# A change to a kernel

A Trainium2 kernel in raw Bass. Each change is traced through the code before it is run; then its result is given, and at the end why.

## The inputs

From the reference program:

~~~python
D_MODEL = 2048
BATCH = 1
SEQ = 512
DEPTH = 1
GRID_W = 64
HEAD_DIM = 128
MIX_WIDTH = D_MODEL
NA_WIDTH = MIX_WIDTH // 2
DA_WIDTH = MIX_WIDTH - NA_WIDTH
NA_HEADS = NA_WIDTH // HEAD_DIM
DA_HEADS = DA_WIDTH // HEAD_DIM
DA_QK_DIM = HEAD_DIM // 2
NA_WIN_ROWS_MAX = 8
NA_WIN_COLS = 16
T5_BUCKETS = 32
T5_MAX_DIST = 128
D_FF = -(-8 * D_MODEL // (3 * 256)) * 256
Q_BLOCK = 128
EPS = 1e-6
PROJ_WIDTH = 3 * NA_WIDTH + 2 * DA_HEADS * 2 * DA_QK_DIM + DA_WIDTH
kernel_name = "hybrid_na_diffattn_adaln_block"
_drawn_inputs = setup_inputs
def setup_inputs(seed: int = 0) -> dict:
    key = jax.random.key(seed)
    ks = jax.random.split(key, 20)
    f32 = jnp.float32
    D = D_MODEL
    nrm = lambda k, shape, s: jax.random.normal(k, shape, f32) * s
    return {
        "x": nrm(ks[0], (BATCH, SEQ, D), 1.0),
        "c": nrm(ks[1], (BATCH, D), 1.0),
        "w_ada": nrm(ks[2], (DEPTH, D, 6 * D), 0.5 * D ** -0.5),
        "b_ada": nrm(ks[3], (DEPTH, 6 * D), 0.01),
        "norm1_g": 1.0 + nrm(ks[4], (DEPTH, D), 0.02),
        "w_in": nrm(ks[5], (DEPTH, D, PROJ_WIDTH), D ** -0.5),
        "na_rpb": nrm(ks[6], (DEPTH, NA_HEADS, 2 * NA_WIN_ROWS_MAX - 1, 2 * NA_WIN_COLS - 1), 0.5),
        "na_out_g": 1.0 + nrm(ks[7], (DEPTH, NA_WIDTH), 0.02),
        "da_lambda": nrm(ks[8], (DEPTH, 4, DA_QK_DIM), 0.1),
        "da_subln_g": 1.0 + nrm(ks[9], (DEPTH, HEAD_DIM), 0.02),
        "t5_table": nrm(ks[10], (T5_BUCKETS, DA_HEADS), 0.5),
        "w_out": nrm(ks[11], (DEPTH, MIX_WIDTH, D), MIX_WIDTH ** -0.5),
        "norm2_g": 1.0 + nrm(ks[12], (DEPTH, D), 0.02),
        "w_gate": nrm(ks[13], (DEPTH, D, D_FF), D ** -0.5),
        "w_up": nrm(ks[14], (DEPTH, D, D_FF), D ** -0.5),
        "w_down": nrm(ks[15], (DEPTH, D_FF, D), D_FF ** -0.5),
        "final_g": 1.0 + nrm(ks[16], (D,), 0.02),
    }
def setup_inputs(seed=0):
    import zlib
    import numpy as np
    out = dict(_drawn_inputs(seed))
    spreads = {}
    factors = {'b_ada': 3.978,
     'norm1_g': 8.0,
     'na_out_g': 8.0,
     'da_lambda': 5.745,
     'da_subln_g': 8.0,
     't5_table': 2.825,
     'norm2_g': 8.0,
     'final_g': 2.906}
    for name, (base, spread) in spreads.items():
        noise = np.random.default_rng([zlib.crc32(name.encode()), seed]).standard_normal(out[name].shape)
        drawn = base * np.exp(spread * noise) if base else spread * noise
        out[name] = __import__('jax').numpy.asarray(drawn.astype(out[name].dtype))
    for name, factor in factors.items():
        out[name] = (out[name] * factor).astype(out[name].dtype)
    return out
~~~

## The kernel

This version passes the check below. Parts that the changes do not touch are left out, as marked.

~~~python
import math
from contextlib import ExitStack
import numpy as np
import concourse.bass as bass
from concourse import mybir
from concourse.alu_op_type import AluOpType as ALU
F32 = mybir.dt.float32
F32R = mybir.dt.float32r
ACT = mybir.ActivationFunctionType
AX = mybir.AxisListType
P = 128
D = 2048
S = 512
KT = D // P
QB = S // P
NH = 16
NAH = 8
GW = 64
WIN = 16
RR, RC = 15, 31
GR = S // GW
TC = GW // QB
SUB = 8
SW = SUB * GR
NSUB = GW // SUB
# ... lines 26 to 28 left out
FF = 5632
FT = FF // P
CH = 4
FC = FT // CH
HALF = KT // 2
PW = HALF * P
DK = (6, 5)
HS = S // 2
NPL = 4
FS = FT - NPL
NF = 7
# ... lines 40 to 45 left out
BW = 2 * (NAH - 1) * GW
RAW_A, RAW_B = 6, 4
FIRST = 2
KA, KB = 8, 5
# ... lines 50 to 55 left out
ADA_O = 72
MIX_POOL = 12
MLP0 = WO0 + 2 * KT
STR0 = MLP0 + 4 * NPL
# ... lines 60 to 65 stand in the diff
    b = np.where(n < 8, n, np.minimum(large, 15))
    return [int(np.argmax(b == t)) for t in range(16)] + [S]
def layer(nc, x, c, w_ada, b_ada, norm1_g, w_first, w_in, rpb, na_g, lam_p, sub_g, t5, w_out, norm2_g, w_gu, w_down,
          final_g, out):
    ctx = ExitStack()
    with ctx:
        def sb(name, cols, dt=F32, parts=P):
            return ctx.enter_context(nc.sbuf_tensor(name, [parts, cols], dt))
        def sem(name):
            return ctx.enter_context(nc.semaphore(name))
# ... lines 76 to 83 stand in the diff
        W_lo = sb("W_lo", 2 * PW, F32R)
        raw_at = (nc.sbuf_base + 31) // 32 * 32
        raw = sb("raw", RAW_A * PW)
        W2_hi = nc.alloc_sbuf_tensor_at("W2_hi", [P, PW], F32R, offset=raw_at + RAW_B * PW * 4)
        W2_lo = nc.alloc_sbuf_tensor_at("W2_lo", [P, PW], F32R, offset=raw_at + (RAW_B + 1) * PW * 4)
        sq_at = (nc.sbuf_base + 31) // 32 * 32
# ... lines 90 to 108 left out
        sb("line_pad", (-((nc.sbuf_base + 31) // 32 * 32) % LINE) // 4 or 16)
        overlay = (nc.sbuf_base + 31) // 32 * 32
        assert overlay % LINE == 0 and x_at % LINE == 0
        att = sb("att", 8192)
        q_lo, k_lo = sb("q_lo", S, F32R), sb("k_lo", S, F32R)
# ... lines 114 to 131 stand in the diff
        PT = [[split_att[:, S * (2 * i + w):S * (2 * i + w + 1)] for w in range(2)] for i in range(2)]
        q_hi, k_hi, V_hi = [split_att[:, S * i:S * (i + 1)] for i in (4, 5, 6)]
        vT = att[:, 13 * S:14 * S]
        V_low = nc.alloc_sbuf_tensor_at("V_low", [P, S], F32R, offset=x_at + (KT - 1) * S * 4)
# ... lines 136 to 140 left out
        first = [att[:, 1024 * s:1024 * s + 1024] for s in range(8)]
        mod_rows = [att[:, 2048 * s:2048 * s + 2048] for s in range(4)]
        sq1 = [sq[:, 0:S], sq[:, S:2 * S], gate, ftile]
        key_stage = [adar[:, S * s:S * s + S] for s in range(4)]
        key_land = raw[:, RAW_B * PW:RAW_B * PW + S]
        rpb_d = nc.dram_tensor("rpb_d", [2 * PAD + NAH * RR * RC], F32, kind="Internal")
# ... lines 147 to 154 stand in the diff
        key_banks = (Pb[1], Pb[0], Sb[0], Sb[1], Tb[0], Tb[1], Ob, Mb)
        c_banks = (Sb[0], Sb[1], Tb[0], Tb[1])
        raw_in = [sem(f"raw_in{i}") for i in range(RAW_A)]
        hi_done, lo_done = sem("hi_done"), sem("lo_done")
        used = sem("used")
# ... lines 160 to 192 left out
        na_scaled = sem("na_scaled")
        mix_hi, mix_ready, mix_ready_p = sem("mix_hi"), sem("mix_ready"), sem("mix_ready_p")
        x_new = sem("x_new")
        t_made, h2_hi = sem("t_made"), sem("h2_hi")
# ... lines 197 to 204 stand in the diff
        y_made, y_out = sem("y_made"), sem("y_out")
        def blocks(ap):
            return ap.rearrange("p (q t) -> p q t", t=P)
        def w_parts(slot):
            if slot < 2:
                return W_hi[:, slot * PW:slot * PW + PW], W_lo[:, slot * PW:slot * PW + PW]
            return W2_hi[:, :], W2_lo[:, :]
        def form_parts(slot):
            if slot < 2:
                hi, lo = w_parts(slot)
                return hi.rearrange("p (k c) -> p k c", c=HS), lo.rearrange("p (k c) -> p k c", c=HS)
            c0 = (slot - 3) * 4 * S
            return [h[:, c0:c0 + 4 * S].rearrange("p (k c) -> p k c", c=S)[:, :, HS:S] for h in (H_hi, H_lo)]
        def raw_part(slot):
# ... lines 219 to 232 stand in the diff
            return (hi, lo, full), k
        def f_home(t):
            triple, k = f_place(t)
# ... lines 236 to 247 left out
        def down_cols(q, by_row):
            return DK[down_piece(q, by_row)[0] % 2] * P
        def landings(slot, group):
            return 16 * group + 16 * (3, 3, 4, 4, 1 - NK, 1 - NK)[slot]
# ... lines 252 to 254 left out
        LATE_SLOTS = (2, 3, 0, 1)
# ... lines 256 to 265 left out
        def wait_before(eng, passed, what, value):
            eng.wait_ge(what, value)
# ... lines 268 to 296 left out
        def _(sp):
            def load(slot, src, cols):
                sp.dma_start(raw[:, slot * PW:slot * PW + cols], src).then_inc(raw_in[slot], 16)
            def load_head(p, w, each):
                piece = w + 2 * (each == 4 and w >= 2)
                if isinstance(p, int) and p < FIRST:
                    half, c0 = piece % 2, (3 * p + piece // 2) * P
# ... lines 304 to 355 left out
            def load_na_bias(a):
                for r in range(GR):
                    src = bass.AP(rpb_d, PAD + r * RC - SUB, [[RR * RC, NAH], [1, TC], [RC, GR], [1, 4 * SUB]])
# ... lines 359 to 399 left out
            for w in range(RAW_B):
                sp.wait_ge(lo_done, 6 * (NH - 1) + w + 1)
                load(w, w_out[PAIR_SRC[w]], PW)
            for j in range(4):
                sp.wait_ge(lo_done, WO0 + j + 1)
# ... lines 405 to 412 left out
            with sp.Fori(1, KT // 2 - 1) as i:
                for v in range(AO):
                    if v < 4:
                        sp.wait_ge(lo_done, 4 * i + (WO0 + v + 1))
# ... lines 417 to 419 left out
            for j in range(4):
                sp.wait_ge(lo_done, MLP0 - 4 + j + 1)
                load(j, w_gu[PAIR_SRC[j]], PW)
            with sp.Fori(1, NPL) as f:
                for j in range(4):
                    sp.wait_ge(lo_done, 4 * f + (MLP0 + j - 3))
                    load(j, w_gu[bass.ds(4 * f + j, 1)].rearrange("a p n -> (a p) n"), PW)
            def load_form(f, slot):
                load(slot, w_gu[bass.ds(4 * f + slot, 1)].rearrange("a p n -> (a p) n"), PW)
            for slot, j in ((0, 0), (2, 2), (3, 3), (1, 1)):
# ... lines 430 to 442 stand in the diff
                row = 2 * i + ((2 * c + p // 2) * KT + b)
# ... lines 444 to 454 stand in the diff
                sp.wait_ge(lo_done, down_no(0, 0, q - 3))
                load_down(0, 0, q)
            def load_pair(c, i, by_row=False):
                for q in range(8):
                    sp.wait_ge(lo_done, down_no(c, i, q - 3))
                    load_down(c, i, q, by_row)
# ... lines 461 to 470 left out
        def _(pe):
            def tile(bank, w, j, src_hi, src_lo, k, start, stop):
                wh, wl = w[0][:, j * P:j * P + P], w[1][:, j * P:j * P + P]
                xh, xl = src_hi[:, k * S:k * S + S], src_lo[:, k * S:k * S + S]
# ... lines 475 to 477 left out
            def piece(n, slot, bank, src_hi, src_lo, kts, last_k, between=()):
                pe.wait_ge(lo_done, n + 1)
                for j, k in enumerate(kts):
                    if j in between:
                        between[j]()
                    mm = tile(bank, w_parts(slot), j, src_hi, src_lo, k, k == 0, k == last_k)
                mm.then_inc(used, 1)
            def pair(n, banks, ready, between1=(), between2=()):
                for order, slots, n1, between in ((PAIR1, (0, 2), n, between1), (PAIR2, (1, 2), n + 2, between2)):
                    seen = set()
                    for i, (b, k) in enumerate(order):
                        if i in between:
                            between[i]()
                        if b not in seen:
                            pe.wait_ge(lo_done, n1 + b + 1)
# ... lines 493 to 495 left out
                        mm = tile(banks[b], w_parts(slots[b]), k % HALF, H_hi, H_lo, k, k == 0, k == KT - 1)
                        if k % HALF == HALF - 1:
                            mm.then_inc(used, 1)
            def half_kts(h):
                return range(HALF * h, HALF * h + HALF)
            def scores(a, kind, q):
# ... lines 502 to 507 left out
                for m in range(maps):
# ... lines 509 to 512 left out
                    cols = slice(q * P, q * P + P)
# ... lines 514 to 537 left out
            def weigh_na(a, g):
# ... lines 539 to 543 left out
                def part(v, out, c0, first=False, last=False):
# ... lines 545 to 651 left out
            pe.matmul(Mb[:, :], ones[:, :], rstd[:, :], start=False, stop=True).then_inc(sq_summed, 1)
# ... lines 653 to 655 left out
            for k in range(KT):
                pe.wait_ge(lo_done, k + 1)
                pe.wait_ge(h_ready, k + 1)
                for b in range(KA):
                    mm = tile(key_banks[b], w_parts(k % 2), b, H_hi, H_lo, k, k == 0, k == KT - 1)
                mm.then_inc(used, 1)
# ... lines 662 to 666 left out
            for h in range(2):
                head_piece(0, h, 4, {j: lambda k=k: pe.wait_ge(h_shifted, k + 1) for j, k in enumerate(half_kts(h))})
# ... lines 669 to 681 left out
            last = NH - 1
# ... lines 683 to 693 left out
            with pe.Fori(1, KT // 2) as i:
                for b in range(2):
                    m = 2 * i + b
                    pe.wait_ge(x_new, m - 1)
                    for h in range(2):
                        piece(2 * m + (WO0 + h), h, Tb[b], H_hi, H_lo, half_kts(h), KT - 1)
            col_sum(1)
            pair(MLP0, Pb, lambda k: pe.wait_ge(mlp_ready, k + 1))
            with pe.Fori(1, NPL) as f:
                for g in range(2):
                    pe.wait_ge(f_made if g else gated, f)
                    for h in range(2):
# ... lines 706 to 742 stand in the diff
            def down_pair(c, i, banks, banks_free, f_wait=False, by_row=False):
                for q in range(8):
                    p, b = down_piece(q, by_row)
                    if p == 0:
                        banks_free(b)
                    t0 = FD * c + (0, DK[0], FC, FC + DK[0])[p]
                    n = down_no(c, i, q)
                    pe.wait_ge(lo_done, n + 1)
                    wh, wl = w_parts(q % 2)
                    for j in range(DK[p % 2]):
                        t = t0 + j
                        if f_wait and b == 0:
                            pe.wait_ge(f_ready, t + 1)
                        hi, lo = wh[:, j * P:j * P + P], wl[:, j * P:j * P + P]
                        xh, xl, _ = f_home(t)
                        pe.matmul(banks[b][:, :], hi, xh, start=(p == 0 and j == 0), stop=False)
                        pe.matmul(banks[b][:, :], hi, xl, start=False, stop=False)
                        mm = pe.matmul(banks[b][:, :], lo, xh, start=False, stop=(p == 3 and j == DK[1] - 1))
# ... lines 761 to 768 stand in the diff
            with pe.Fori(1, HALF // 2) as j:
                two_pairs(0, j)
            two_pairs(1, 0, f_wait=True)
            with pe.Fori(1, HALF // 2 - 1) as j:
# ... lines 773 to 776 left out
        def _(act):
            def split(n, slot, raw_slot, count, cols=PW, slot_free=2):
                act.wait_ge(raw_in[raw_slot], count)
                if slot_free:
                    act.wait_ge(used, n + (1 - slot_free))
                act.activation(w_parts(slot)[0][:, 0:cols], raw[:, raw_slot * PW:raw_slot * PW + cols],
                               ACT.Copy).then_inc(hi_done, 1)
# ... lines 784 to 793 left out
            def take_out(p, w, each, views, what, scale):
                act.wait_ge(used, piece_no(p, w, each) + 1)
                act.activation(*views, ACT.Copy, scale=scale).then_inc(what, 1)
            def take_q(p, each, kind):
                take_out(p, 1, each, q_views(kind, q_hi, Pb[0][:, :]), q_high, -q_scale(kind))
            def take_v4(p, kind):
                if kind == "na":
                    last = NSUB - 1
                    dst, src = key_subs(vT, False), key_subs(Pb[1][:, :], True)
                    act.wait_ge(used, piece_no(p, 3, 4) + 1)
                    act.activation(dst[:, 0], src[:, last], ACT.Copy).then_inc(v_part, 1)
# ... lines 805 to 807 left out
            def take_turned_na(a, g):
# ... lines 809 to 811 left out
                act.activation(PN_hi[:, g * S:g * S + S], Tb[g][:, :], ACT.Copy).then_inc(t_high, 2)
            def take_turned(a, k):
# ... lines 814 to 816 left out
                act.activation(PT[k % 2][0], Tb[k % 2][:, :], ACT.Copy).then_inc(t_high, 1)
            def take_v_high(a):
                act.wait_ge(v_turned, a + 1)
                act.activation(V_hi, Mb[:, :], ACT.Copy).then_inc(v_high, 1)
# ... lines 821 to 1001 left out
            last = NH - 1
            def split_out(i, j, slot=None, slot_free=2):
                if j == 4:
                    i, j = i + 1, 0
                split(4 * i + (WO0 + j), j % 2 if slot is None else slot, j, landings(j, i + NH),
                      slot_free=slot_free)
# ... lines 1008 to 1040 left out
                    split_out(KT // 2, 3, 2)
            def split_gu(f, j, slot_free=2):
                split(MLP0 + 4 * f + j, j % 2, j, landings(j, f + GRP0), slot_free=slot_free)
            def t_high_half(u):
# ... lines 1045 to 1057 stand in the diff
            for f in range(1, NPL):
                for j in range(1, 4):
                    split_gu(f, j)
                    if 3 * f - 4 + j < HALF:
                        t_high_half(3 * f - 4 + j)
                act.wait_ge(used, MLP0 + 4 * f + 2)
                act.wait_ge(f_made, f)
                act.activation(gate, Pb[0][:, :], ACT.Silu).then_inc(gated, 1)
# ... lines 1066 to 1097 stand in the diff
                    f_landed(act, t)
                    hi, _, full = f_home(t)
                    act.activation(hi, full, ACT.Copy).then_inc(f_hi, 1)
            def split_down(c, i, q, by_row=False, slot_free=2):
                if isinstance(q, int) and q == 8:
# ... lines 1103 to 1114 stand in the diff
                split_down(0, 0, q)
                f_high(*ts)
            for q in range(1, 9):
                split_down(0, 1, q)
                if q <= 28 - FD:
                    f_high(FD + q - 1)
            def down_pair(c, i, by_row=False, end=9):
                for q in range(1, end):
                    split_down(c, i, q, by_row)
# ... lines 1124 to 1135 left out
        def _(dve):
            def split(n, slot, raw_slot, cols=PW):
                dve.wait_ge(hi_done, n + 1)
                hi, lo = w_parts(slot)
                dve.tensor_tensor(lo[:, 0:cols], raw[:, raw_slot * PW:raw_slot * PW + cols], hi[:, 0:cols].bitcast(F32),
                                  ALU.subtract).then_inc(lo_done, 1)
            def split_head(p, w, each):
                split(piece_no(p, w, each), w % 2, w)
            def dot(wt, acc, count_sem):
                half = acc % 2
# ... lines 1146 to 1504 left out
            def out_pair(i):
# ... lines 1506 to 1539 left out
                dve.tensor_copy(modp[:, bass.ds(AO * i + (64 + ADA_O - AO), AO)], st[:, 0:AO]).then_inc(kept, 1)
# ... lines 1541 to 1571 left out
            def split_gu(f, j):
                split(MLP0 + 4 * f + j, j % 2, j)
            def make_t(u):
                s0 = 6 * u
                half = slice(u * HS, u * HS + HS)
                for i, (dst, k) in enumerate(((Ea, u), (Eb, u + HALF))):
                    at = slice(k * S, k * S + S)
# ... lines 1579 to 1600 stand in the diff
            dve.wait_ge(gated, 1)
            dve.wait_ge(used, MLP0 + 4)
            dve.tensor_tensor(ftile, gate, Pb[1][:, :], ALU.mult).then_inc(f_made, 1)
            for f in range(1, NPL):
                for j in range(1, 4):
                    split_gu(f, j)
                    u = 3 * f - 4 + j
                    if u < HALF:
# ... lines 1609 to 1658 stand in the diff
                    dve.wait_ge(f_hi, t + 1)
                    hi, lo, full = f_home(t)
                    dve.tensor_tensor(lo, full, hi.bitcast(F32), ALU.subtract).then_inc(f_ready, 1)
            def split_down(c, i, q, by_row=False):
                if q == 8:
                    c, i, q = (c, i + 1, 0) if not isinstance(i, int) or i < HALF - 1 else (c + 1, 0, 0)
# ... lines 1665 to 1675 stand in the diff
                          (8, ())):
# ... lines 1677 to 1683 stand in the diff
                    f_low(FD + q - 1)
            for b in range(2):
                add_down(0, 1, b, Tb)
            def down_pair(c, i, banks, by_row=False):
                for q in range(1, 9):
                    if not (by_row and q == 8):
                        split_down(c, i, q, by_row)
                    if by_row and q == 6:
                        add_down(c, i, 0, banks, by_row)
                for b in range(1 if by_row else 0, 2):
                    add_down(c, i, b, banks, by_row)
# ... lines 1695 to 1712 left out
            for k in range(KT):
                xk = X[:, k * S:k * S + S]
                dve.scalar_tensor_tensor(xk, xk, gfin[:, k:k + 1], Mb[:, :], ALU.mult, ALU.mult).then_inc(y_made, 1)
        @block.gpsimd
        def _(pool):
# ... lines 1718 to 1732 left out
            for t in range(16):
                lo, hi = starts[t], starts[t + 1]
# ... lines 1735 to 1767 left out
            def da_bias(a):
                src = bass.AP(t5_d, 0, [[1024, NAH], [1, P], [1, BW]])
                pool.dma_start(bias, src[bass.ds(a - NAH, 1)].rearrange("a p u -> (a p) u")).then_inc(bias_in, 16)
            def add_square(k, n):
# ... lines 1772 to 1774 left out
                pool.tensor_tensor(sqacc[:, :], sqacc[:, :], sq[:, S:2 * S], ALU.add).then_inc(sq_added, 1)
# ... lines 1776 to 1795 left out
            for k in range(MIX_POOL):
                pool.wait_ge(mix_hi, k + 1)
                pool.tensor_tensor(H_lo[:, k * S:k * S + S], X[:, k * S:k * S + S], H_hi[:, k * S:k * S + S].bitcast(F32),
                                   ALU.subtract).then_inc(mix_ready_p, 1)
# ... lines 1800 to 1807 left out
            def store_f(f):
                pool.wait_ge(f_made, f + 1)
                pool.dma_start(f_d.ap()[bass.ds(f, 1)].rearrange("a p n -> (a p) n"), ftile).then_inc(f_stored, 16)
            def load_f(r, n_used):
                t0, t1 = F_RUNS[r]
                pool.wait_ge(used, n_used)
                pool.wait_ge(f_stored, 16 * t1)
                triple, k = f_place(t0)
                land = triple[2][:, k * S:(k + t1 - t0) * S].rearrange("p (t n) -> p t n", n=S)
# ... lines 1817 to 1823 stand in the diff
            pool.memset(sqacc[:, :], 0.0).then_inc(acc_zero, 1)
            for r, q in ((7, 2), (8, 2), (9, 4), (10, 4), (11, 6), (12, 6)):
                load_f(r, down_no(0, HALF - 1, q))
            pool.wait_ge(acc_zero, 3)
            with pool.Fori(0, KT - 1) as m:
# ... lines 1829 to 1870 left out
~~~

## The check

Each version is built for the chip and then run in the instruction-level simulator with its race detector on. The run must end, and the outputs must be finite and agree with the reference within bounds. A version can fail by a data race, a semaphore race, a deadlock, NaN or inf, wrong values, a read of memory that it has not written, or a refusal by the build. The simulator fills memory that was never written with NaN and refuses most reads of bytes that still belong to an earlier tile.

## Change 1, to the kernel above

~~~diff
--- before.py
+++ after.py
@@ -60,6 +60,9 @@
 DOWN0 = STR0 + NF * FS
 GRP0 = NH + KT // 2
 PAD = 64
+SPLIT_NO = {"A11": 0, "A22": 2, "S3": 3, "S2": 4, "S1": 5, "A12": 6, "S4": 8}
+FORM_SLOT = {"A11": 0, "A22": 1, "S2": 0, "S3": 3, "S1": 4, "A12": 1, "S4": 3}
+FORM_RAW = {"A11": 0, "A22": 3, "S2": 3, "S3": 0, "S1": 2, "A12": 1, "S4": 1}
 def bucket_starts():
     n = np.arange(S)
     large = 8 + np.floor(2 * np.log2(np.maximum(n, 1) / 8) + 1e-9).astype(int)
@@ -76,8 +79,8 @@
         def bank(name):
             return ctx.enter_context(nc.psum_tensor(name, [P, S], F32))
         h_at = (nc.sbuf_base + 31) // 32 * 32
-        H_hi = sb("H_hi", KT * S, F32R)
-        H_lo = sb("H_lo", KT * S, F32R)
+        H = sb("H", 2 * KT * S, F32R)
+        H_hi, H_lo = H[:, 0:KT * S], H[:, KT * S:2 * KT * S]
         x_at = (nc.sbuf_base + 31) // 32 * 32
         X = sb("X", KT * S)
         W_hi = sb("W_hi", 2 * PW, F32R)
@@ -114,18 +117,21 @@
         adar = sb("adar", 2 * 1024)
         csb = sb("csb", D)
         TW = HALF * HS
-        def form_pair(name, hi_at, lo_at):
-            hi = nc.alloc_sbuf_tensor_at(name + "_hi", [P, TW], F32R, offset=hi_at)
-            lo = nc.alloc_sbuf_tensor_at(name + "_lo", [P, TW], F32R, offset=lo_at)
-            return hi, lo, nc.alloc_sbuf_tensor_at(name + "_f", [P, TW], F32, offset=lo_at)
-        T1, T2, T3 = [form_pair(f"T{i + 1}", overlay + 8 * i * TW, overlay + 8 * i * TW + 4 * TW) for i in range(3)]
-        T4 = form_pair("T4", raw_at + RAW_B * PW * 4, sq_at)
+        def form_pair(name, at):
+            both = nc.alloc_sbuf_tensor_at(name, [P, 2 * TW], F32R, offset=at)
+            return both[:, 0:TW], both[:, TW:2 * TW], nc.alloc_sbuf_tensor_at(name + "_f", [P, TW], F32, offset=at + 4 * TW)
+        def hi_lo(hi, lo):
+            return bass.AP(hi.tensor, hi.offset, [hi.ap[0], [lo.offset - hi.offset, 2], hi.ap[1]])
+        assert sq_at == raw_at + RAW_B * PW * 4 + 4 * TW
+        T1, T2, T3 = [form_pair(f"T{i + 1}", overlay + 8 * i * TW) for i in range(3)]
+        T4 = form_pair("T4", raw_at + RAW_B * PW * 4)
         tail = nc.alloc_sbuf_tensor_at("tail", [P, 4 * HS], F32, offset=overlay + 24 * TW)
         Ea, Eb = tail[:, 0:S], tail[:, S:2 * S]
-        p1s, u2, u3, u4 = [tail[:, HS * i:HS * i + HS] for i in range(4)]
+        p1s, u2, u3 = tail[:, 0:S], tail[:, 0:HS], tail[:, S:S + HS]
         H_f = nc.alloc_sbuf_tensor_at("H_f", [P, KT * S], F32, offset=h_at + KT * S * 4)
         gf = sb("gf", 2 * S)
         gate, ftile = gf[:, 0:S], gf[:, S:2 * S]
+        gate_a, gate_b = gate[:, 0:HS], gate[:, HS:S]
         E0 = [att[:, S * q:S * q + S] for q in range(4)]
         E1 = [att[:, S * (4 + q):S * (5 + q)] for q in range(2)]
         split_att = nc.alloc_sbuf_tensor_at("split_att", [P, 7 * S], F32R, offset=overlay + 6 * S * 4)
@@ -147,8 +153,9 @@
         t5_d = nc.dram_tensor("t5_d", [NAH, 1024], F32, kind="Internal")
         f_d = nc.dram_tensor("f_d", [FT, P, S], F32, kind="Internal")
         keys_d = nc.dram_tensor("keys_d", [NK, P, S], F32, kind="Internal")
-        Pb = [bank("P0"), bank("P1")]
-        Sb = [bank("S0"), bank("S1")]
+        PS = ctx.enter_context(nc.psum_tensor("PS", [P, 2 * S], F32))
+        Pb = [bank("P0"), PS[:, 0:S]]
+        Sb = [PS[:, S:2 * S], bank("S1")]
         Tb = [bank("T0"), bank("T1")]
         Ob = bank("O")
         Mb = bank("M")
@@ -197,8 +204,8 @@
         mlp_ready = sem("mlp_ready")
         gated, f_made, f_hi = sem("gated"), sem("f_made"), sem("f_hi")
         t_step, t_hi, t_lo = sem("t_step"), sem("t_hi"), sem("t_lo")
-        summed, p1_kept, u_made = sem("summed"), sem("p1_kept"), sem("u_made")
-        c12_made, gate_a, gate_b = sem("c12_made"), sem("gate_a"), sem("gate_b")
+        summed, p1_kept, b_kept, u_made = sem("summed"), sem("p1_kept"), sem("b_kept"), sem("u_made")
+        c11_made, c12_made, c2_made, silu_made = sem("c11_made"), sem("c12_made"), sem("c2_made"), sem("silu_made")
         f_stored, f_ready = sem("f_stored"), sem("f_ready")
         f_in = [sem(f"f_in{i}") for i in range(7)]
         dve_passed, pool_passed = sem("dve_passed"), sem("pool_passed")
@@ -219,14 +226,16 @@
             return raw[:, slot * PW:slot * PW + PW]
         def raw_form(slot):
             return raw_part(slot).rearrange("p (k c) -> p k c", c=HS)
-        FORM_SLOT = (0, 1, 3, 4, 0, 1, 3)
-        FORM_RAW = (0, 3, 0, 2, 3, 1, 1)
+        def nth(f):
+            return f - (NPL - 1)
+        def split_no(f, a):
+            return STR0 + 1 if isinstance(f, int) and f == NPL and a == "A11" else NF * f + (STR0 - NF * NPL + SPLIT_NO[a])
         def form_no(f, i):
             return NF * f + (STR0 - NF * NPL + i)
         def f_place(t):
             t = t if t < 28 else t - 28
             if t < 8 or 12 <= t < 16:
-                (hi, lo, full), k = (T3, T1, None, T2)[t // 4], t % 4
+                (hi, lo, full), k = (T2, T3, None, T1)[t // 4], t % 4
             else:
                 hi, lo, full = H_hi, H_lo, H_f
                 k = {2: t - 4, 4: t - 8, 5: t - 8, 6: t - 24}[t // 4]
@@ -430,13 +439,13 @@
                 sp.wait_ge(lo_done, STR0 - 4 + j + 1)
                 load_form(NPL, slot)
             with sp.Fori(NPL + 1, FT) as f:
-                sp.wait_ge(summed, 4 * f + (3 - 4 * (NPL + 1)))
+                sp.wait_ge(lo_done, split_no(f, "S3") - NF)
                 load_form(f, 0)
-                sp.wait_ge(lo_done, form_no(f, 4 - NF))
+                sp.wait_ge(lo_done, split_no(f, "S1") - NF)
                 load_form(f, 2)
                 sp.wait_ge(summed, 4 * f + (4 - 4 * (NPL + 1)))
                 load_form(f, 3)
-                sp.wait_ge(lo_done, form_no(f, 0))
+                sp.wait_ge(lo_done, split_no(f, "S4") - NF)
                 load_form(f, 1)
             def load_down(c, i, q, by_row=False):
                 p, b = down_piece(q, by_row)
@@ -444,11 +453,12 @@
                 k0 = DK[0] * P * (p % 2)
                 cols = down_cols(q, by_row)
                 load(q % 4, w_down[bass.ds(row, 1)].rearrange("a p n -> (a p) n")[:, k0:k0 + cols], cols)
-            sp.wait_ge(summed, 4 * FS - 1)
+            sp.wait_ge(lo_done, split_no(FT - 1, "S3"))
             load_down(0, 0, 0)
-            sp.wait_ge(lo_done, DOWN0)
+            sp.wait_ge(lo_done, split_no(FT - 1, "S1"))
+            load_down(0, 0, 2)
+            sp.wait_ge(lo_done, split_no(FT - 1, "S4"))
             load_down(0, 0, 1)
-            load_down(0, 0, 2)
             sp.wait_ge(summed, 4 * FS)
             load_down(0, 0, 3)
             for q in range(4, 8):
@@ -706,37 +716,41 @@
                         piece(4 * f + (MLP0 + 2 * g + h), h, Pb[g], H_hi, H_lo, half_kts(h), KT - 1)
             def column(src, k0, c0, step):
                 return [[a[:, (k0 + j) * step + c0:(k0 + j) * step + c0 + HS] for a in src[0:2]] for j in range(HALF)]
-            H = (H_hi, H_lo)
-            B11, B21, B22 = column(H, 0, 0, S), column(H, HALF, 0, S), column(H, HALF, HS, S)
+            Hs = (H_hi, H_lo)
+            B11, B21, B22 = column(Hs, 0, 0, S), column(Hs, HALF, 0, S), column(Hs, HALF, HS, S)
             T1c, T2c, T3c, T4c = [column(t, 0, 0, HS) for t in (T1, T2, T3, T4)]
-            def form(f, i, bank, rhs, start=True, reopen=False):
-                pe.wait_ge(lo_done, form_no(f, i + 1))
-                wh, wl = form_parts(FORM_SLOT[i])
-                out = bank[:, 0:HS]
+            def form(f, a, bank, rhs, start=True, reopen=False):
+                pe.wait_ge(lo_done, split_no(f, a))
+                wh, wl = form_parts(FORM_SLOT[a])
+                out = bank[:, 0:S].rearrange("p (w c) -> p w c", w=2)
                 for j in range(HALF):
                     hi, lo = [w[:, j // 2, (j % 2) * P:(j % 2) * P + P] for w in (wh, wl)]
-                    xh, xl = rhs[j]
-                    pe.matmul(out, hi, xh, start=start and j == 0, stop=False, skip_group_check=reopen)
-                    pe.matmul(out, hi, xl, start=False, stop=False, skip_group_check=reopen)
-                    mm = pe.matmul(out, lo, xh, start=False, stop=j == HALF - 1, skip_group_check=reopen)
+                    pe.matmul(out, hi, hi_lo(*rhs[j]), start=start and j == 0, stop=False, skip_group_check=reopen)
+                    mm = pe.matmul(out[:, 0, :], lo, rhs[j][0], start=False, stop=j == HALF - 1,
+                                   skip_group_check=reopen)
                 mm.then_inc(used, 1)
             def product_set(f, first=False):
-                pe.wait_ge(gated, NPL) if first else pe.wait_ge(gate_a, f - NPL)
-                form(f, 0, Pb[0], B11, reopen=True)
+                pe.wait_ge(gated, NPL) if first else pe.wait_ge(c11_made, nth(f) - 1)
+                form(f, "A11", Pb[0], B11, reopen=True)
                 if first:
                     pe.wait_ge(f_made, NPL)
                     pe.wait_ge(t_lo, 4 * HALF)
                 else:
-                    pe.wait_ge(u_made, 5 * f - 5 * NPL)
-                form(f, 1, Pb[1], T4c)
-                form(f, 2, Sb[0], T3c)
-                form(f, 3, Sb[1], T1c)
-                form(f, 4, Tb[0], T2c)
-                pe.wait_ge(p1_kept, f - (NPL - 1))
-                form(f, 5, Pb[0], B21, start=False, reopen=True)
+                    pe.wait_ge(c2_made, 2 * f - 2 * NPL)
+                form(f, "A22", Pb[1], T4c)
                 if not first:
-                    pe.wait_ge(c12_made, f - NPL)
-                form(f, 6, Tb[1], B22)
+                    pe.wait_ge(u_made, 4 * f - (4 * NPL + 3))
+                form(f, "S2", Tb[0], T2c)
+                if not first:
+                    pe.wait_ge(u_made, 4 * f - 4 * NPL)
+                form(f, "S3", Sb[1], T3c)
+                if not first:
+                    pe.wait_ge(c12_made, 2 * f - 2 * NPL)
+                form(f, "S1", Sb[0], T1c, reopen=True)
+                pe.wait_ge(p1_kept, nth(f))
+                form(f, "A12", Pb[0], B21, start=False, reopen=True)
+                pe.wait_ge(c2_made, 2 * f - (2 * NPL - 2))
+                form(f, "S4", Sb[0], B22, start=False, reopen=True)
             product_set(NPL, True)
             with pe.Fori(NPL + 1, FT) as f:
                 product_set(f)
@@ -761,8 +775,8 @@
                     mm.then_inc(used, 1)
             def added(c, i):
                 return lambda b: pe.wait_ge(x_new, 2 * i + (KT * (c + 1) - 3 + b))
-            down_pair(0, 0, Sb, lambda b: pe.wait_ge(u_made, 5 * FS), f_wait=True)
-            down_pair(0, 1, Tb, lambda b: pe.wait_ge(c12_made, FS))
+            down_pair(0, 0, (Ob, Mb), lambda b: pe.wait_ge(u_made, 4 * FS - 3), f_wait=True)
+            down_pair(0, 1, Tb, lambda b: pe.wait_ge(u_made, 4 * FS - 3))
             def two_pairs(c, j, f_wait=False, by_row=False):
                 down_pair(c, 2 * j, Sb, added(c, 2 * j), f_wait)
                 down_pair(c, 2 * j + 1, Tb, added(c, 2 * j + 1), by_row=by_row)
@@ -1045,13 +1059,13 @@
                 for i, t in enumerate((T1, T3, T2, T4)):
                     act.wait_ge(t_step, 6 * u + 3 + i)
                     act.activation(t[0][:, u * HS:u * HS + HS], t[2][:, u * HS:u * HS + HS], ACT.Copy).then_inc(t_hi, 1)
-            def split_form(f, i, what, value, free):
+            def split_form(f, a, what, value, free):
                 act.wait_ge(what, value)
                 act.wait_ge(used, free)
-                act.activation(form_parts(FORM_SLOT[i])[0], raw_form(FORM_RAW[i]), ACT.Copy).then_inc(hi_done, 1)
-            def split_loaded(f, i, free):
-                slot = FORM_RAW[i]
-                split_form(f, i, raw_in[slot], landings(slot, f + GRP0), free)
+                act.activation(form_parts(FORM_SLOT[a])[0], raw_form(FORM_RAW[a]), ACT.Copy).then_inc(hi_done, 1)
+            def split_loaded(f, a, free):
+                slot = FORM_RAW[a]
+                split_form(f, a, raw_in[slot], landings(slot, f + GRP0), free)
             split_gu(1, 0, 4)
             act.wait_ge(used, MLP0 + 3)
             act.activation(gate, Pb[0][:, :], ACT.Silu).then_inc(gated, 1)
@@ -1066,32 +1080,39 @@
                 if f < NPL - 1:
                     split_gu(f + 1, 0)
                 else:
-                    split_loaded(NPL, 0, STR0 - 1)
-            def silu_11(f):
+                    split_loaded(NPL, "A11", STR0 - 1)
+            split_loaded(NPL, "A22", STR0)
+            def keep_p1(f, first):
+                act.wait_ge(used, form_no(f, 1))
+                if not first:
+                    act.wait_ge(c12_made, 2 * f - (2 * NPL + 1))
+                act.activation(p1s, Pb[0][:, 0:S], ACT.Copy).then_inc(p1_kept, 1)
+            def keep_11(f):
                 act.wait_ge(used, form_no(f, 6))
                 act.wait_ge(f_made, f)
-                act.activation(gate[:, 0:HS], Pb[0][:, 0:HS], ACT.Silu).then_inc(gate_a, 1)
-            def silu_12(f):
-                act.wait_ge(c12_made, f - (NPL - 1))
-                act.activation(gate[:, HS:S], u4, ACT.Silu).then_inc(gate_b, 1)
-            def product_set(f, first=False):
+                act.activation(gate_a, Pb[0][:, HS:S], ACT.Copy).then_inc(b_kept, 1)
+            def silu(f):
+                act.wait_ge(c11_made, nth(f))
+                act.wait_ge(c12_made, 2 * f - (2 * NPL - 2))
+                act.activation(gate, gate, ACT.Silu).then_inc(silu_made, 1)
+            def product_set(f, first=False, last=False):
+                split_form(f, "S3", summed, 4 * f + (1 - 4 * NPL), form_no(f, 0))
+                split_form(f, "S2", summed, 4 * f + (3 - 4 * NPL), form_no(f, 1))
+                split_form(f, "S1", summed, 4 * f + (2 - 4 * NPL), form_no(f, 0))
+                keep_p1(f, first)
+                split_loaded(f, "A12", form_no(f, 2))
                 if not first:
-                    split_loaded(f, 0, form_no(f, -2))
-                    silu_11(f - 1)
-                split_loaded(f, 1, form_no(f, 0 if first else -1))
-                split_form(f, 2, summed, 4 * f + (1 - 4 * NPL), form_no(f, 0))
-                if not first:
-                    silu_12(f - 1)
-                split_form(f, 3, summed, 4 * f + (2 - 4 * NPL), form_no(f, 0))
-                act.wait_ge(used, form_no(f, 1))
-                if not first:
-                    act.wait_ge(u_made, 5 * f - (5 * NPL + 4))
-                act.activation(p1s, Pb[0][:, 0:HS], ACT.Copy).then_inc(p1_kept, 1)
-                split_form(f, 4, summed, 4 * f + (3 - 4 * NPL), form_no(f, 1))
-                split_loaded(f, 5, form_no(f, 2))
-                split_form(f, 6, summed, 4 * f + (4 - 4 * NPL), form_no(f, 3))
+                    silu(f - 1)
+                if last:
+                    split_down(0, 0, 0, slot_free=5)
+                else:
+                    split_loaded(f + 1, "A11", form_no(f, 3))
+                split_form(f, "S4", summed, 4 * f + (4 - 4 * NPL), form_no(f, 4))
+                keep_11(f)
+                if not last:
+                    split_loaded(f + 1, "A22", form_no(f, 6))
             product_set(NPL, True)
-            with act.Fori(NPL + 1, FT) as f:
+            with act.Fori(NPL + 1, FT - 1) as f:
                 product_set(f)
             def f_high(*ts):
                 for t in ts:
@@ -1103,12 +1124,11 @@
                     c, i, q = (c, i + 1, 0) if not isinstance(i, int) or i < HALF - 1 else (c + 1, 0, 0)
                 split(down_no(c, i, q), q % 2, q % 4, 16 * (2 * i + (8 * 2 * c + FT + GRP0 + q // 4)) + landings(q % 4, 0),
                       down_cols(q, by_row), slot_free)
-            split_down(0, 0, 0, slot_free=3)
-            silu_11(FT - 1)
-            f_high(0, 1, 2, 3)
+            product_set(FT - 1, last=True)
+            f_high(0, 1)
             split_down(0, 0, 1, slot_free=3)
-            f_high(4, 5)
-            silu_12(FT - 1)
+            f_high(2, 3, 4, 5)
+            silu(FT - 1)
             f_high(6, 7)
             for q, ts in ((2, (8, 9, 10)), (3, (11, 12, 13)), (4, (14, 15, 16)), (5, (17, 18, 19)), (6, (20, 21)), (7, ()),
                           (8, ())):
@@ -1579,22 +1599,22 @@
                     dve.tensor_tensor(dst, H_hi[:, at].bitcast(F32), H_lo[:, at].bitcast(F32), ALU.add).then_inc(t_step, 1)
                 b11, b12, b21, b22 = Ea[:, 0:HS], Ea[:, HS:S], Eb[:, 0:HS], Eb[:, HS:S]
                 dve.wait_ge(t_step, s0 + 1)
-                dve.tensor_tensor(T1[2][:, half], b12, b11, ALU.subtract).then_inc(t_step, 1)
+                dve.tensor_tensor(T1[2][:, half], b11, b12, ALU.subtract).then_inc(t_step, 1)
                 dve.wait_ge(t_step, s0 + 2)
                 dve.tensor_tensor(T3[2][:, half], b22, b12, ALU.subtract).then_inc(t_step, 1)
                 dve.wait_ge(t_step, s0 + 3)
-                dve.tensor_tensor(T2[2][:, half], b22, T1[2][:, half], ALU.subtract).then_inc(t_step, 1)
+                dve.tensor_tensor(T2[2][:, half], b22, T1[2][:, half], ALU.add).then_inc(t_step, 1)
                 dve.wait_ge(t_step, s0 + 5)
-                dve.tensor_tensor(T4[2][:, half], b21, T2[2][:, half], ALU.subtract).then_inc(t_step, 1)
+                dve.tensor_tensor(T4[2][:, half], T2[2][:, half], b21, ALU.subtract).then_inc(t_step, 1)
             def t_low(u):
                 half = slice(u * HS, u * HS + HS)
                 for i, (hi, lo, full) in enumerate((T1, T3, T2, T4)):
                     dve.wait_ge(t_hi, 4 * u + i + 1)
                     dve.tensor_tensor(lo[:, half], full[:, half], hi[:, half].bitcast(F32), ALU.subtract).then_inc(t_lo, 1)
-            def split_form(f, i):
-                dve.wait_ge(hi_done, form_no(f, i + 1))
-                hi, lo = form_parts(FORM_SLOT[i])
-                dve.tensor_tensor(lo, raw_form(FORM_RAW[i]), hi.bitcast(F32), ALU.subtract).then_inc(lo_done, 1)
+            def split_form(f, a):
+                dve.wait_ge(hi_done, split_no(f, a))
+                hi, lo = form_parts(FORM_SLOT[a])
+                dve.tensor_tensor(lo, raw_form(FORM_RAW[a]), hi.bitcast(F32), ALU.subtract).then_inc(lo_done, 1)
             def add_raw(dst, a, b):
                 dve.tensor_tensor(raw_part(dst), raw_part(a), raw_part(b), ALU.add).then_inc(summed, 1)
             split_gu(1, 0)
@@ -1609,50 +1629,97 @@
                         make_t(u)
                     if 0 < u <= HALF:
                         t_low(u - 1)
-                split_gu(f + 1, 0) if f < NPL - 1 else split_form(NPL, 0)
+                split_gu(f + 1, 0) if f < NPL - 1 else split_form(NPL, "A11")
                 dve.wait_ge(gated, f + 1)
                 dve.wait_ge(used, MLP0 + 4 * f + 4)
                 dve.wait_ge(f_stored, 16 * f)
                 dve.tensor_tensor(ftile, gate, Pb[1][:, :], ALU.mult).then_inc(f_made, 1)
-            def c_12(f):
+            def halves(ap):
+                return ap.rearrange("p (w c) -> p w c", w=2)
+            def u_2(f):
+                dve.wait_ge(used, form_no(f, 3))
+                dve.wait_ge(p1_kept, nth(f))
+                dve.tensor_tensor(p1s, Tb[0][:, 0:S], p1s, ALU.subtract).then_inc(u_made, 1)
+            def u_2_fold(f):
+                dve.wait_ge(u_made, 4 * f - (4 * NPL - 1))
+                dve.tensor_tensor(u2, p1s[:, 0:HS], p1s[:, HS:S], ALU.add).then_inc(u_made, 1)
+            def u_3a(f):
+                dve.wait_ge(used, form_no(f, 4))
+                dve.wait_ge(u_made, 4 * f - (4 * NPL - 2))
+                dve.tensor_tensor(u3, u2, Sb[1][:, 0:HS], ALU.subtract).then_inc(u_made, 1)
+            def u_3b(f):
+                dve.wait_ge(u_made, 4 * f - (4 * NPL - 3))
+                dve.tensor_tensor(u3, u3, Sb[1][:, HS:S], ALU.subtract).then_inc(u_made, 1)
+            def c_2(f):
+                up, part = halves(ftile), PS[:, :].rearrange("p (w h c) -> p w h c", w=2, h=2)
+                dve.wait_ge(used, form_no(f, 5))
+                dve.wait_ge(u_made, 4 * f - (4 * NPL - 4))
+                dve.wait_ge(f_stored, 16 * f)
+                dve.tensor_tensor(up, u3.unsqueeze(1).broadcast_to([P, 2, HS]), part[:, :, 0, :], ALU.subtract)\
+                    .then_inc(c2_made, 1)
+                dve.wait_ge(c2_made, 2 * f - (2 * NPL - 1))
+                dve.tensor_tensor(up, up, part[:, :, 1, :], ALU.subtract).then_inc(c2_made, 1)
+            def c_11(f):
+                dve.wait_ge(b_kept, nth(f))
+                dve.tensor_tensor(gate_a, gate_a, Pb[0][:, 0:HS], ALU.add).then_inc(c11_made, 1)
+            def c_12a(f):
                 dve.wait_ge(used, form_no(f, 7))
-                dve.wait_ge(u_made, 5 * f - 5 * (NPL - 1))
-                dve.tensor_tensor(u4, Tb[1][:, 0:HS], u4, ALU.subtract).then_inc(c12_made, 1)
+                dve.wait_ge(u_made, 4 * f - (4 * NPL - 4))
+                dve.tensor_tensor(gate_b, Sb[0][:, 0:HS], u2, ALU.subtract).then_inc(c12_made, 1)
+            def c_12b(f):
+                dve.wait_ge(c12_made, 2 * f - (2 * NPL - 1))
+                dve.tensor_tensor(gate_b, gate_b, Sb[0][:, HS:S], ALU.add).then_inc(c12_made, 1)
             def f_product(f):
-                dve.wait_ge(gate_a, f - (NPL - 1))
-                dve.wait_ge(gate_b, f - (NPL - 1))
+                dve.wait_ge(silu_made, nth(f))
+                dve.wait_ge(c2_made, 2 * f - (2 * NPL - 2))
                 dve.tensor_tensor(ftile, ftile, gate, ALU.mult).then_inc(f_made, 1)
-            def product_set(f, first=False):
-                g5 = 5 * f - 5 * NPL
-                if not first:
-                    split_form(f, 0)
+            def sum_3(f):
                 dve.wait_ge(raw_in[2], landings(2, f + GRP0))
                 add_raw(0, 0, 2)
-                split_form(f, 1)
+            def sum_1(f):
+                dve.wait_ge(raw_in[3], landings(3, f + GRP0))
+                add_raw(2, 2, 3)
+            def sum_2(f):
+                dve.wait_ge(summed, 4 * f - (4 * NPL - 2))
+                add_raw(3, 3, 0)
+            def sum_4(f):
+                dve.wait_ge(summed, 4 * f - (4 * NPL - 3))
+                add_raw(1, 1, 3)
+            def product_set(f, first=False, last=False):
+                split_form(f, "S3")
                 if not first:
-                    c_12(f - 1)
-                add_raw(2, 2, 3)
+                    c_12a(f - 1)
+                split_form(f, "S2")
+                split_form(f, "S1")
+                if not first:
+                    c_12b(f - 1)
+                split_form(f, "A12")
+                u_2(f)
                 if not first:
                     f_product(f - 1)
-                split_form(f, 2)
-                add_raw(3, 3, 0)
-                split_form(f, 3)
-                split_form(f, 4)
-                split_form(f, 5)
-                add_raw(1, 1, 3)
-                split_form(f, 6)
-                dve.wait_ge(used, form_no(f, 5))
-                dve.wait_ge(p1_kept, f - (NPL - 1))
-                dve.tensor_tensor(u2, Tb[0][:, 0:HS], p1s, ALU.subtract).then_inc(u_made, 1)
-                dve.wait_ge(u_made, g5 + 1)
-                dve.tensor_tensor(u3, u2, Sb[0][:, 0:HS], ALU.subtract).then_inc(u_made, 1)
-                dve.tensor_tensor(u4, u2, Sb[1][:, 0:HS], ALU.add).then_inc(u_made, 1)
-                dve.wait_ge(u_made, g5 + 2)
-                dve.wait_ge(f_stored, 16 * f)
-                dve.tensor_tensor(ftile[:, 0:HS], u3, Pb[1][:, 0:HS], ALU.add).then_inc(u_made, 1)
-                dve.tensor_tensor(ftile[:, HS:S], u3, Sb[1][:, 0:HS], ALU.add).then_inc(u_made, 1)
+                u_2_fold(f)
+                sum_4(f)
+                u_3a(f)
+                if last:
+                    split(DOWN0 - 1, 0, 0, down_cols(0, False))
+                else:
+                    split_form(f + 1, "A11")
+                u_3b(f)
+                split_form(f, "S4")
+                c_2(f)
+                if not last:
+                    sum_3(f + 1)
+                c_11(f)
+                if not last:
+                    sum_1(f + 1)
+                    split_form(f + 1, "A22")
+                    sum_2(f + 1)
+            sum_3(NPL)
+            sum_1(NPL)
+            split_form(NPL, "A22")
+            sum_2(NPL)
             product_set(NPL, True)
-            with dve.Fori(NPL + 1, FT) as f:
+            with dve.Fori(NPL + 1, FT - 1) as f:
                 product_set(f)
             def f_low(*ts):
                 for t in ts:
@@ -1665,11 +1732,12 @@
                 split(down_no(c, i, q), q % 2, q % 4, down_cols(q, by_row))
             def add_down(c, i, b, banks, by_row=False):
                 update_x(2 * i + b, banks[b], 5 * KT, down_no(c, i, 4 * b + 4 if by_row else 7 + b))
-            split_down(0, 0, 0)
-            f_low(0, 1, 2, 3)
+            product_set(FT - 1, last=True)
+            f_low(0, 1)
             split_down(0, 0, 1)
-            f_low(4, 5)
-            c_12(FT - 1)
+            f_low(2, 3, 4, 5)
+            c_12a(FT - 1)
+            c_12b(FT - 1)
             f_low(6, 7)
             f_product(FT - 1)
             for q, ts in ((2, (8, 9, 10)), (3, (11, 12, 13)), (4, (14, 15, 16)), (5, (17, 18, 19)), (6, (20, 21)), (7, ()),
@@ -1677,7 +1745,7 @@
                 split_down(0, 0, q)
                 f_low(*ts)
             for b in range(2):
-                add_down(0, 0, b, Sb)
+                add_down(0, 0, b, (Ob, Mb))
             for q in range(1, 9):
                 split_down(0, 1, q)
                 if q <= 28 - FD:
@@ -1817,7 +1885,7 @@
                 pool.dma_start(land, f_d.ap()[t0:t1].rearrange("t p n -> p t n")).then_inc(f_in[r % 7], 16)
             with pool.Fori(0, FT - 1) as f:
                 store_f(f)
-            for r, n in enumerate((DOWN0 - 4, DOWN0 - 3, DOWN0 - 3, DOWN0 - 2, DOWN0, DOWN0, DOWN0)):
+            for r, n in enumerate((DOWN0 - 4, DOWN0 - 3, DOWN0 - 2, DOWN0 - 2, DOWN0, DOWN0, DOWN0)):
                 load_f(r, n)
             store_f(FT - 1)
             pool.wait_ge(x_new, KT + 1)
~~~

### Trace

1. Hunks in order.
   - Tables SPLIT_NO, FORM_SLOT and FORM_RAW are keyed by form name.
   - H is one tensor, with H_hi and H_lo as views. form_pair makes one tensor for the hi and lo of each T. hi_lo builds a 3-D operand. p1s widens to S, u4 goes, gate_a/gate_b become views.
   - PS covers two banks (Pb[1], Sb[0]).
   - Semaphores b_kept, c11_made, c2_made and silu_made are added; gate_a and gate_b go.
   - split_no and nth are new, and f_place permutes T.
   - SP load waits change.
   - PE `form` writes 512 columns; order A11, A22, S2, S3, S1, A12, S4. The first down pair uses (Ob, Mb).
   - ACT and DVE bodies are rescheduled, with the last set peeled. T1 and T4 change sign.
   - Pool load waits change.

2. Layout. TW = 8·256 = 2048. `assert sq_at == raw_at + RAW_B * PW * 4 + 4 * TW`: raw holds 6·1024 floats and (6−4)·1024·4 = 8192 = 4·TW, so it holds. H_f stays at h_at + KT·S·4, where the H_lo view starts. PSUM: P0, PS (2), S1, T0, T1, O, M make eight banks.

3. Is the hi_lo operand legal? Both views share one tensor, and the step is 8192 elements for H and 2048 for T, inside a row of 16384 or 4096. Partitions come from dim 0. 2×256 = 512 columns fill one bank, within the matmul limit.

4. Do the halves add up? `hi` times hi_lo leaves hi·xh in half 0 and hi·xl in half 1; `lo` times rhs[j][0] adds to half 0. The starting matmul covers all 512 columns, so every bit is set before S4 and A12 accumulate with start=False. The final stop names only half 0. The Trainium skill's PSUM page says last_mm has no observable effect and that the region is the whole bank, so the values stand; a group check on half 1 is a residual risk.

5. Algebra, in old terms: T1' = −T1; T2 = b22+b11−b12, unchanged; T4' = −T4. Old ftile was u3+Pb[1] and u3+Sb[1], and old u4 was u2+S1·T1. Now c_2 gives u3−Pb[1] and u3−Sb[0], the same with both products negated. Old C12 = S4·B22 − u2 − S1·T1. New Sb[0] = S1·T1' + S4·B22, minus u2: equal. u_2 subtracts both halves of P1 and the fold sums them; u_3a and u_3b subtract both halves of S3·T3. c_11 adds half 0 to the kept half 1. All agree.

6. Split numbering, relative to STR0. ACT emits A11=1, A22=2, then S3=3, S2=4, S1=5, A12=6, A11'=7, S4=8, A22'=9. For f=5, A11 = 7+0 and A22 = 7+2, matching; f=4 A11 is the special case 1. DVE emits the same order. At f=43, A12=279, down piece 0 = 280 = DOWN0 (`split(DOWN0 - 1, 0, 0, ...)` waits hi_done 280), S4=281. Piece 1 then waits 282 and gets it. PE waits 281 for piece 0, which covers it.

7. Weight slots, PE `used` within a set: A11 1, A22 2, S2 3, S3 4, S1 5, A12 6, S4 7. Slot 3 for S3 waits 0, after the previous S4; S4 waits 4, after S3. Slot 0 for S2 waits 1, for A11' waits 3. Slot 1 for A12 waits 2, for A22' waits 6. Slot 4 waits 0. At the end, slot_free=5 gives DOWN0−4 = S2 of f=43, the last user of slot 0; piece 1 waits DOWN0−1 = A12.

8. Raw slots. sum_3 overwrites raw 0 after A11's lo split, which waited on hi_done. sum_2 overwrites raw 3 after A22's. sum_4 overwrites raw 1 after A12's. Does SP overwrite raw 0 while sum_2 reads it? It waits for S3's lo split, queued behind sum_2 on VectorE, a strict FIFO per the Trainium skill's PSUM page; SP's counter comes from that later instruction. Raw 2 waits for S1's split, after sum_3 and sum_1. Raw 3 waits summed 4. Raw 1 waits S4. sum_2 and sum_4 wait summed 2 and 3, which cover their own inputs.

9. PSUM, f=4 then 5. keep_p1 reads Pb[0] after used 1; A12 waits p1_kept 1. keep_11 reads after used 6, c_11 waits b_kept 1, A11(5) waits c11_made 1. c_2 reads both PS banks after used 5; S4 waits c2_made 2, A22(5) waits 2. S2(5) waits u_made 1 (u_2), S3(5) waits 4 (u_3b), S1(5) waits c12_made 2. A middle trip, f=20, waits c2_made 32, u_made 61 and 64: the values of set 19. Only one tensor input of each DVE instruction is in PSUM.

10. SBUF temporaries. u2 lies in p1s's first half: keep_p1(5) waits c12_made 1, after c_12a(4) read u2. Fold waits u_made 1, u_3a 2, u_3b 3, c_2 4. keep_11(f) waits f_made f, hence f_product(f−1). Silu waits c11 and both c12 increments; f_product waits silu_made. c_2 waits f_stored 16f before overwriting ftile.

11. Could the steady loop stall? DVE set 5: S3 needs ACT, which needs used STR0+7 (S4 of 4), reached after c_2(4) and its lo split. c_12a follows. A11(5) has c11 already, A22(5) has c2. A12's hi needs keep_p1, needing c_12a only. f_product(4) needs silu(4), which ACT issues right after A12 with c12_made 2 supplied by c_12b before. sum_4 follows and releases S4. sum_3(6) needs a load released by S1's split; sum_1(6) one released by summed 4, and SP issues slot 3 before slot 1. No cycle.

12. Tail. At f=43 T2 frees at DOWN0−4, T3 at −3, T1 and slot 4 at −2. f_place puts t 0–3 in T2, 4–7 in T3, 12–15 in T1; t 8–11 take H k 4–7, whose high columns are slot 4. The waits −4, −3, −2, −2 fit, assuming F_RUNS (left out) follows those groups; k 0–3 and 8–15 wait DOWN0. ACT's silu(43) follows f_high(5), while DVE issues c_12b after f_low(5): no cycle. Pool's store_f(43) follows loads that need used ≤ DOWN0 and the `f_stored` of earlier stores.

13. Down banks. Ob and Mb are not touched by the forms; their earlier readers precede mlp_ready on the printed path. Tb[0] is guarded by u_made 157 = 4·39+1, u_2 of f=43; Tb[1] is now unused by forms. down_pair(0, 2) on Sb waits x_new 17 and 18, raised by DVE behind c_12b and u_3b.

14. Weighing: no printed line yields a fault. The riskiest new access is c_2's read across both PS banks, closed by `pe.wait_ge(c2_made, 2 * f - (2 * NPL - 2))` before S4 and `2 * f - 2 * NPL` before the next A22. What remains is the half-bank stop and left-out uses of H_hi, Pb[1] or Sb[0] as tensors. The forecast is that it passes.

Verdict before the run: it passes the check (chance of passing: 80 in 100).

### Result

The version passed the check. It also gave the right result on a Trainium2 chip.

## Why change 1 passed

A near version read memory that it had not written, or went out of bounds:

~~~text
RuntimeError: Attempt to read data for sbuf tensor Hw_67 (id: 62) accessed memory that's potentially conflicting with
  - H_hi (line 76, 
~~~

From that version to this one:

~~~diff
--- before.py
+++ after.py
@@ -80,6 +80,6 @@
             return ctx.enter_context(nc.psum_tensor(name, [P, S], F32))
         h_at = (nc.sbuf_base + 31) // 32 * 32
-        H_hi = sb("H_hi", KT * S, F32R)
-        H_lo = sb("H_lo", KT * S, F32R)
+        H = sb("H", 2 * KT * S, F32R)
+        H_hi, H_lo = H[:, 0:KT * S], H[:, KT * S:2 * KT * S]
         x_at = (nc.sbuf_base + 31) // 32 * 32
         X = sb("X", KT * S)
@@ -118,17 +118,12 @@
         csb = sb("csb", D)
         TW = HALF * HS
-        def form_pair(name, hi_at, lo_at):
-            hi = nc.alloc_sbuf_tensor_at(name + "_hi", [P, TW], F32R, offset=hi_at)
-            lo = nc.alloc_sbuf_tensor_at(name + "_lo", [P, TW], F32R, offset=lo_at)
-            return hi, lo, nc.alloc_sbuf_tensor_at(name + "_f", [P, TW], F32, offset=lo_at)
-        def both_parts(name, at, cols):
-            both = nc.alloc_sbuf_tensor_at(name, [P, 2 * cols], F32R, offset=at)
-            return both[:, :].rearrange("p (w c) -> p w c", w=2)
-        T1, T2, T3 = [form_pair(f"T{i + 1}", overlay + 8 * i * TW, overlay + 8 * i * TW + 4 * TW) for i in range(3)]
-        T4 = form_pair("T4", raw_at + RAW_B * PW * 4, sq_at)
+        def form_pair(name, at):
+            both = nc.alloc_sbuf_tensor_at(name, [P, 2 * TW], F32R, offset=at)
+            return both[:, 0:TW], both[:, TW:2 * TW], nc.alloc_sbuf_tensor_at(name + "_f", [P, TW], F32, offset=at + 4 * TW)
+        def hi_lo(hi, lo):
+            return bass.AP(hi.tensor, hi.offset, [hi.ap[0], [lo.offset - hi.offset, 2], hi.ap[1]])
         assert sq_at == raw_at + RAW_B * PW * 4 + 4 * TW
-        T1w, T2w, T3w = [both_parts(f"T{i + 1}w", overlay + 8 * i * TW, TW) for i in range(3)]
-        T4w = both_parts("T4w", raw_at + RAW_B * PW * 4, TW)
-        Hw = both_parts("Hw", h_at, KT * S)
+        T1, T2, T3 = [form_pair(f"T{i + 1}", overlay + 8 * i * TW) for i in range(3)]
+        T4 = form_pair("T4", raw_at + RAW_B * PW * 4)
         tail = nc.alloc_sbuf_tensor_at("tail", [P, 4 * HS], F32, offset=overlay + 24 * TW)
         Ea, Eb = tail[:, 0:S], tail[:, S:2 * S]
@@ -721,7 +716,8 @@
                         piece(4 * f + (MLP0 + 2 * g + h), h, Pb[g], H_hi, H_lo, half_kts(h), KT - 1)
             def column(src, k0, c0, step):
-                return [src[:, :, (k0 + j) * step + c0:(k0 + j) * step + c0 + HS] for j in range(HALF)]
-            B11, B21, B22 = column(Hw, 0, 0, S), column(Hw, HALF, 0, S), column(Hw, HALF, HS, S)
-            T1c, T2c, T3c, T4c = [column(t, 0, 0, HS) for t in (T1w, T2w, T3w, T4w)]
+                return [[a[:, (k0 + j) * step + c0:(k0 + j) * step + c0 + HS] for a in src[0:2]] for j in range(HALF)]
+            Hs = (H_hi, H_lo)
+            B11, B21, B22 = column(Hs, 0, 0, S), column(Hs, HALF, 0, S), column(Hs, HALF, HS, S)
+            T1c, T2c, T3c, T4c = [column(t, 0, 0, HS) for t in (T1, T2, T3, T4)]
             def form(f, a, bank, rhs, start=True, reopen=False):
                 pe.wait_ge(lo_done, split_no(f, a))
@@ -730,6 +726,6 @@
                 for j in range(HALF):
                     hi, lo = [w[:, j // 2, (j % 2) * P:(j % 2) * P + P] for w in (wh, wl)]
-                    pe.matmul(out, hi, rhs[j], start=start and j == 0, stop=False, skip_group_check=reopen)
-                    mm = pe.matmul(out[:, 0, :], lo, rhs[j][:, 0, :], start=False, stop=j == HALF - 1,
+                    pe.matmul(out, hi, hi_lo(*rhs[j]), start=start and j == 0, stop=False, skip_group_check=reopen)
+                    mm = pe.matmul(out[:, 0, :], lo, rhs[j][0], start=False, stop=j == HALF - 1,
                                    skip_group_check=reopen)
                 mm.then_inc(used, 1)
~~~

The likeliest break is the name under which the right operand is read. The first `form` matmul for each j now takes high and low parts together through `hi_lo(*rhs[j])`. `H_hi, H_lo = H[:, 0:KT * S], H[:, KT * S:2 * KT * S]` makes both parts views of one tensor, and `bass.AP(hi.tensor, hi.offset, ...)` reads that same tensor. The T pairs follow suit: `both[:, 0:TW]`, `both[:, TW:2 * TW]`. Dim 0 stays the partition step. The added step is 8192 elements in a row of 16384 for H, and 2048 in 4096 for T, so the read stays inside its row, as the Trainium skill's SBUF page requires.

The near version wrote `H_hi` and `H_lo` as separate tensors, then read the bytes through `Hw = both_parts("Hw", h_at, KT * S)`. Its message names a read of sbuf tensor `Hw_67` conflicting with `H_hi`. The rule comes from the message: the simulator refuses most reads, under a new overlay's name, of bytes that belong to another tensor. `T1w` to `T4w` were built the same way and would likely be refused too (not run). `H_f` and the `_f` overlays survive because a full value is read under the name it was landed or computed under, while its hi and lo parts are written and read through the shared tensor.

The trace in hindsight. The forecast was right. Step 3 decided the operand: "Both views share one tensor", with 8192 and 2048 recounting correctly. It used this for range and legality and did not test who owns the bytes, the risk the near run shows; step 14 ranked `c_2` first instead. Step 11 is false at "needing c_12a only": `keep_p1(5)` also waits `used` at `form_no(5, 1)`, STR0+8, raised by A11(5), which needs `c11_made` 1; the no-cycle finding stands. Step 12 assumed `F_RUNS` and step 6 the value of `down_no`, both left out, and step 13 the earlier readers of Ob and Mb, most of them left out. The result settles the group-check doubt of step 4 and the uses of `Pb[1]`, `Sb[0]` and `H_hi` as views.

To carry over. When a change reads two buffers through one wide operand, check that the operand is built on the tensor under which both were written, not on a fresh overlay of the same address. Then check that its added step stays inside that tensor's row.
